# Final RMS norm overlapped with the last MLP product: ones-vector sums of squares, broadcasts in two PSUM banks, and a reordered output tail

A Trainium2 kernel in Tile, reviewed for correctness before it was run.

## The reference

~~~python
import math
import jax, jax.numpy as jnp
from jax import lax
import numpy as np
D_MODEL = 1024
BATCH = 1
SEQ = 1024
DEPTH = 2
N_MEM = 256
A_HEADS = 4
A_QK_DIM = 64
A_V_DIM = 2 * A_QK_DIM
A_QK_COLS = A_HEADS * 2 * A_QK_DIM
A_WIDTH = A_HEADS * A_V_DIM
POOL_WINDOWS = (2, 4, 8, 16)
POOL_GROUPS = len(POOL_WINDOWS)
POOL_GROUP_DIM = (D_MODEL // 2) // POOL_GROUPS
POOL_WIDTH = POOL_GROUPS * POOL_GROUP_DIM
EVEN_IN = 2 * A_QK_COLS + A_WIDTH + POOL_WIDTH
EVEN_MIX = A_WIDTH + POOL_WIDTH
CONV_WIDTH = 3
CONV_DIM = D_MODEL
X_HEADS = 4
X_HEAD_DIM = D_MODEL // X_HEADS
D_FF = 4 * D_MODEL
REL_BUCKETS = 32
REL_MAX_EXACT = REL_BUCKETS // 2
REL_MAX_DIST = 128
Q_BLOCK = 128
N_EVEN = (DEPTH + 1) // 2
N_ODD = DEPTH // 2
EPS = 1e-6
kernel_name = "hybrid_diffattn_pool_shortconv_trunk"
def rms_norm(x, g):
    xf = x.astype(jnp.float32)
    y = xf * lax.rsqrt(jnp.mean(xf * xf, axis=-1, keepdims=True) + EPS)
    return (y * g.astype(jnp.float32)).astype(x.dtype)
def t5_bucket(n):
    small = n < REL_MAX_EXACT
    nf = jnp.maximum(n, 1).astype(jnp.float32)
    large = REL_MAX_EXACT + (jnp.log(nf / REL_MAX_EXACT)
                             / math.log(REL_MAX_DIST / REL_MAX_EXACT)
                             * (REL_BUCKETS - REL_MAX_EXACT)).astype(jnp.int32)
    large = jnp.minimum(large, REL_BUCKETS - 1)
    return jnp.where(small, n, large)
def diff_attention(q1, q2, k1, k2, v, lam, bias_dist):
    B, S = q1.shape[0], q1.shape[1]
    nb = S // Q_BLOCK
    scale = A_QK_DIM ** -0.5
    qb1 = q1.reshape(B, nb, Q_BLOCK, A_HEADS, A_QK_DIM).transpose(1, 0, 2, 3, 4)
    qb2 = q2.reshape(B, nb, Q_BLOCK, A_HEADS, A_QK_DIM).transpose(1, 0, 2, 3, 4)
    starts = jnp.arange(nb, dtype=jnp.int32) * Q_BLOCK
    kpos = jnp.arange(S, dtype=jnp.int32)
    def block(args):
        qa, qc, start = args
        qpos = start + jnp.arange(Q_BLOCK, dtype=jnp.int32)
        dist = qpos[:, None] - kpos[None, :]
        causal = dist >= 0
        bias = bias_dist[:, jnp.clip(dist, 0, S - 1)]
        def probs(q, k):
            s = jnp.einsum('bqhd,bkhd->bhqk', q, k).astype(jnp.float32) * scale + bias
            s = jnp.where(causal, s, -jnp.inf)
            return jax.nn.softmax(s, axis=-1)
        a = probs(qa, k1) - lam * probs(qc, k2)
        return jnp.einsum('bhqk,bkhd->bqhd', a.astype(v.dtype), v)
    out = lax.map(block, (qb1, qb2, starts))
    return out.transpose(1, 0, 2, 3, 4).reshape(B, S, A_HEADS, A_V_DIM)
def multi_scale_pool(u, pool_w, pool_scale):
    B, S = u.shape[0], u.shape[1]
    ug = u.reshape(B, S, POOL_GROUPS, POOL_GROUP_DIM).astype(jnp.float32)
    c = jnp.concatenate([jnp.zeros((B, 1, POOL_GROUPS, POOL_GROUP_DIM), jnp.float32),
                         jnp.cumsum(ug, axis=1)], axis=1)
    t = jnp.arange(S, dtype=jnp.int32)
    pooled = []
    for gi, w in enumerate(POOL_WINDOWS):
        cg = c[:, :, gi]
        cp = jnp.concatenate([jnp.zeros((B, w - 1, POOL_GROUP_DIM), jnp.float32), cg], axis=1)
        win_sum = cg[:, 1:] - cp[:, :S]
        count = jnp.minimum(t + 1, w).astype(jnp.float32)[None, :, None]
        pooled.append(win_sum / count - ug[:, :, gi])
    p = jnp.stack(pooled, axis=2).astype(u.dtype)
    y = jnp.einsum('bsgc,gcd->bsgd', p, pool_w) * pool_scale.reshape(POOL_GROUPS, POOL_GROUP_DIM)
    return y.reshape(B, S, POOL_WIDTH)
def even_mixer(h, w_in, w_out, lq1, lk1, lq2, lk2, subln_g, pool_w, pool_scale,
               bias_dist, lambda_init):
    B, S = h.shape[0], h.shape[1]
    proj = h @ w_in
    q = proj[..., :A_QK_COLS].reshape(B, S, A_HEADS, 2, A_QK_DIM)
    k = proj[..., A_QK_COLS:2 * A_QK_COLS].reshape(B, S, A_HEADS, 2, A_QK_DIM)
    v = proj[..., 2 * A_QK_COLS:2 * A_QK_COLS + A_WIDTH].reshape(B, S, A_HEADS, A_V_DIM)
    u = proj[..., 2 * A_QK_COLS + A_WIDTH:]
    lam = (jnp.exp(jnp.sum(lq1.astype(jnp.float32) * lk1.astype(jnp.float32)))
           - jnp.exp(jnp.sum(lq2.astype(jnp.float32) * lk2.astype(jnp.float32)))
           + lambda_init)
    o = diff_attention(q[..., 0, :], q[..., 1, :], k[..., 0, :], k[..., 1, :], v, lam, bias_dist)
    o = (rms_norm(o, subln_g) * (1.0 - lambda_init)).reshape(B, S, A_WIDTH)
    y = multi_scale_pool(u, pool_w, pool_scale)
    return jnp.concatenate([o, y], axis=-1) @ w_out
def odd_mixer(h, w_in, conv_w, w_out):
    S = h.shape[1]
    proj = h @ w_in
    b_gate = proj[..., :CONV_DIM]
    c_gate = proj[..., CONV_DIM:2 * CONV_DIM]
    z = c_gate * proj[..., 2 * CONV_DIM:]
    zp = jnp.pad(z, ((0, 0), (CONV_WIDTH - 1, 0), (0, 0)))
    y = zp[:, 0:S] * conv_w[0]
    for tap in range(1, CONV_WIDTH):
        y = y + zp[:, tap:tap + S] * conv_w[tap]
    return (b_gate * y) @ w_out
def cross_attention(h, mem_n, wq, wkv, wo):
    B, S = h.shape[0], h.shape[1]
    M = mem_n.shape[1]
    q = (h @ wq).reshape(B, S, X_HEADS, X_HEAD_DIM)
    kv = (mem_n @ wkv).reshape(B, M, 2, X_HEADS, X_HEAD_DIM)
    s = jnp.einsum('bshd,bmhd->bhsm', q, kv[:, :, 0]).astype(jnp.float32) * X_HEAD_DIM ** -0.5
    p = jax.nn.softmax(s, axis=-1)
    o = jnp.einsum('bhsm,bmhd->bshd', p.astype(h.dtype), kv[:, :, 1]).reshape(B, S, D_MODEL)
    return o @ wo
def sq_relu_mlp(h, w1, w2):
    a = jax.nn.relu(h @ w1)
    return (a * a) @ w2
def setup_inputs(seed: int = 0) -> dict:
    key = jax.random.key(seed)
    ks = iter(jax.random.split(key, 32))
    f32 = jnp.float32
    def nrm(shape, scale):
        return jax.random.normal(next(ks), shape, f32) * scale
    def gain(shape):
        return 1.0 + nrm(shape, 0.02)
    return {
        "x": nrm((BATCH, SEQ, D_MODEL), 1.0),
        "mem": nrm((BATCH, N_MEM, D_MODEL), 1.0),
        "rel_bias": nrm((REL_BUCKETS, A_HEADS), 0.5),
        "mem_norm_g": gain((D_MODEL,)),
        "norm_mix_g": gain((DEPTH, D_MODEL)),
        "norm_xattn_g": gain((DEPTH, D_MODEL)),
        "norm_mlp_g": gain((DEPTH, D_MODEL)),
        "final_norm_g": gain((D_MODEL,)),
        "ab_w_in": nrm((N_EVEN, D_MODEL, EVEN_IN), D_MODEL ** -0.5),
        "ab_w_out": nrm((N_EVEN, EVEN_MIX, D_MODEL), EVEN_MIX ** -0.5),
        "lambda_q1": nrm((N_EVEN, A_QK_DIM), 0.1),
        "lambda_k1": nrm((N_EVEN, A_QK_DIM), 0.1),
        "lambda_q2": nrm((N_EVEN, A_QK_DIM), 0.1),
        "lambda_k2": nrm((N_EVEN, A_QK_DIM), 0.1),
        "subln_g": gain((N_EVEN, A_V_DIM)),
        "pool_w": nrm((N_EVEN, POOL_GROUPS, POOL_GROUP_DIM, POOL_GROUP_DIM), POOL_GROUP_DIM ** -0.5),
        "pool_scale": 1.0 + nrm((N_EVEN, POOL_WIDTH), 0.1),
        "conv_w_in": nrm((N_ODD, D_MODEL, 3 * CONV_DIM), D_MODEL ** -0.5),
        "conv_w": nrm((N_ODD, CONV_WIDTH, CONV_DIM), CONV_WIDTH ** -0.5),
        "conv_w_out": nrm((N_ODD, CONV_DIM, D_MODEL), CONV_DIM ** -0.5),
        "xattn_wq": nrm((DEPTH, D_MODEL, D_MODEL), D_MODEL ** -0.5),
        "xattn_wkv": nrm((DEPTH, D_MODEL, 2 * D_MODEL), D_MODEL ** -0.5),
        "xattn_wo": nrm((DEPTH, D_MODEL, D_MODEL), D_MODEL ** -0.5),
        "mlp_w1": nrm((DEPTH, D_MODEL, D_FF), D_MODEL ** -0.5),
        "mlp_w2": nrm((DEPTH, D_FF, D_MODEL), D_FF ** -0.5),
    }
def reference(x, mem, rel_bias, mem_norm_g, norm_mix_g, norm_xattn_g, norm_mlp_g,
              final_norm_g, ab_w_in, ab_w_out, lambda_q1, lambda_k1, lambda_q2,
              lambda_k2, subln_g, pool_w, pool_scale, conv_w_in, conv_w, conv_w_out,
              xattn_wq, xattn_wkv, xattn_wo, mlp_w1, mlp_w2):
    S = x.shape[1]
    buckets = t5_bucket(jnp.arange(S, dtype=jnp.int32))
    bias_dist = rel_bias.astype(jnp.float32)[buckets].T
    mem_n = rms_norm(mem, mem_norm_g)
    h = x
    for l in range(DEPTH):
        i = l // 2
        hn = rms_norm(h, norm_mix_g[l])
        if l % 2 == 0:
            lambda_init = 0.8 - 0.6 * math.exp(-0.3 * l)
            h = h + even_mixer(hn, ab_w_in[i], ab_w_out[i], lambda_q1[i], lambda_k1[i],
                               lambda_q2[i], lambda_k2[i], subln_g[i], pool_w[i],
                               pool_scale[i], bias_dist, lambda_init)
        else:
            h = h + odd_mixer(hn, conv_w_in[i], conv_w[i], conv_w_out[i])
        h = h + cross_attention(rms_norm(h, norm_xattn_g[l]), mem_n,
                                xattn_wq[l], xattn_wkv[l], xattn_wo[l])
        h = h + sq_relu_mlp(rms_norm(h, norm_mlp_g[l]), mlp_w1[l], mlp_w2[l])
    return rms_norm(h, final_norm_g)
_drawn_inputs = setup_inputs
def setup_inputs(seed=0):
    import zlib
    import numpy as np
    out = dict(_drawn_inputs(seed))
    spreads = {}
    factors = {'mem_norm_g': 8.0,
     'norm_xattn_g': 8.0,
     'final_norm_g': 8.275,
     'lambda_q1': 8.0,
     'subln_g': 4.846,
     'norm_mlp_g': 2.817}
    for name, (base, spread) in spreads.items():
        noise = np.random.default_rng([zlib.crc32(name.encode()), seed]).standard_normal(out[name].shape)
        drawn = base * np.exp(spread * noise) if base else spread * noise
        out[name] = __import__('jax').numpy.asarray(drawn.astype(out[name].dtype))
    for name, factor in factors.items():
        out[name] = (out[name] * factor).astype(out[name].dtype)
    return out
~~~

## The kernel before

This version passed the check below.

Parts that the change does not touch are left out, as marked.

~~~python
import math
from contextlib import ExitStack
import numpy as np
import concourse.bass as bass
import concourse.tile as tile
from concourse import mybir
from concourse._compat import with_exitstack
from concourse.masks import make_identity
F32 = mybir.dt.float32
F32R = mybir.dt.float32r
AF = mybir.ActivationFunctionType
ALU = mybir.AluOpType
AX = mybir.AxisListType
P = 128
D = 1024
S = 1024
KT = D // P
M = 256
H = 512
EPS = 1e-6
NEG = -1.0e30
LAMBDA_INIT = 0.8 - 0.6 * math.exp(0.0)
NSLOT = 44
WR = 4
RATE = 1.9
YGAP = 6
GROUPS = (3, 2, 1, 0)
IN_ORDER = {mybir.EngineType.PE, mybir.EngineType.Activation, mybir.EngineType.DVE}
G_MIX, G_X, G_MLP, G_FIN, G_MEM = (0, 8), (16, 24), (32, 40), 48, 56
C_CONV, C_PSC, C_SUB = 64, 88, 92
NVEC = 93
@with_exitstack
def hybrid_trunk(ctx: ExitStack, tc: tile.TileContext, xT, memT, vecs, lams, rel, onehot, negrow, invcnt,
                 w_qk0, w_in, w_out, pool_w, conv_in, conv_out, wq, wkv, wo, w1, w2, out):
    nc = tc.nc
    cp = ctx.enter_context(tc.tile_pool(name="cp", bufs=1))
    sb = ctx.enter_context(tc.tile_pool(name="sb", bufs=1))
    small = ctx.enter_context(tc.tile_pool(name="small", bufs=8))
    pp = ctx.enter_context(tc.tile_pool(name="pp", bufs=2, space=bass.MemoryType.PSUM))
    dp = ctx.enter_context(tc.tile_pool(name="dp", bufs=1, space=bass.MemoryType.DRAM))
    def slot(name, dt=F32, shape=(P, S)):
        return sb.tile(list(shape), dt, tag="A", bufs=NSLOT, name=name)
    def pair(name, shape=(P, S)):
        return slot(f"{name}h", F32R, shape), slot(f"{name}l", F32R, shape)
    def psg(name, shape=(P, S)):
        return pp.tile(list(shape), F32, tag="g", bufs=2, name=name)
    def psb(name, shape=(P, H), tag="b"):
        return pp.tile(list(shape), F32, tag=tag, bufs=2, name=name)
    def f32(t):
        return t.bitcast(F32)
    def half(h):
        return slice(h * H, (h + 1) * H)
    def cut(hi, lo, src, scale=None):
        if scale is None:
            nc.scalar.activation(hi, src, AF.Copy)
            nc.vector.tensor_sub(lo, src, f32(hi))
        else:
            nc.scalar.activation(hi, src, AF.Copy, scale=scale)
            nc.vector.scalar_tensor_tensor(lo, src, scale, f32(hi), op0=ALU.mult, op1=ALU.subtract)
    FLAT = (P, KT, P)
    order = [(FLAT, w_in[8])]
    for h in range(1, 4):
        order.append((FLAT, w_in[12 + GROUPS[h - 1]]))
        order += [(FLAT, w_in[4 * i + h]) for i in range(3)]
    order.append((FLAT, w_in[12 + GROUPS[3]]))
    for l in range(2):
        order += [((P, 2, H), wkv[l, c, kp]) for c in range(4) for kp in range(4)]
# ... lines 68 to 80 left out
    def w_load():
        while state["loaded"] < len(order):
# ... lines 83 to 87 left out
            for i, src in enumerate(srcs):
                raw = sb.tile(list(shape), F32, tag="wr", bufs=WR, name=f"wr{u}_{i}")
                nc.sync.dma_start(raw, src)
                raws[u].append(raw)
            state["held"] += len(srcs)
            state["loaded"] += 1
    def w_cut():
# ... lines 95 to 99 left out
        hi = sb.tile(shape, F32R, tag="wh", bufs=2, name=f"wh{u}_{g}")
        lo = sb.tile(shape, F32R, tag="wl", bufs=2, name=f"wl{u}_{g}")
        done = False
        if len(raw) == 1:
            cut(hi, lo, raw[0])
            done = True
        else:
            a, b = raw[0], raw[1]
            if g == 0 and u in tails:
                t = sb.tile(shape, F32, tag="wt", bufs=1, name=f"wt{u}")
                raw.append(t)
                nc.vector.tensor_add(t[:, 4:], b[:, :4], b[:, 4:])
                nc.vector.tensor_sub(t[:, :4], b[:, :4], a[:, :4])
# ... lines 113 to 115 left out
            elif u in tails:
                if g < 3:
                    cut(hi, lo, raw[g])
                else:
                    cut(hi[:, :4], lo[:, :4], a[:, 4:])
                    done = True
            elif g == 0:
                t = sb.tile(shape, F32, tag="wt", bufs=1, name=f"wt{u}")
                raw.append(t)
                nc.vector.tensor_add(t[:, 4:], b[:, :4], b[:, 4:])
                nc.vector.tensor_sub(t[:, :4], a[:, :4], t[:, 4:])
# ... lines 127 to 133 left out
            else:
                cut(hi[:, :4], lo[:, :4], b[:, 4:])
                done = True
        cuts.append((hi, lo))
        state["group"] += 1
        if done:
# ... lines 140 to 143 left out
    def w_next():
        while len(cuts) < state["used"] + 2 and state["unit"] < len(order):
            w_cut()
        state["used"] += 1
        return cuts[state["used"] - 1]
    class Act:
        def __init__(self):
            self.t = {}
        def part(self, k, i, h):
            return self.t[k][i][:, half(h)]
    class Halves(Act):
        def put(self, name, k, src):
            t = [slot(f"{name}{k}_{h}", F32R) for h in range(2)]
            self.t[k] = t
            for h in range(2):
                cut(t[h][:, :H], t[h][:, H:], src[:, half(h)])
        def part(self, k, i, h):
            return self.t[k][h][:, i * H : (i + 1) * H]
    def steps(outs, w, act, k, ks=KT):
        hi, lo = w
        for wt, i in ((hi, 0), (hi, 1), (lo, 0)):
            for h, ps in outs:
                nc.tensor.matmul(ps, wt[:, k, :], act.part(k, i, h),
                                 start=(k == 0 and wt is hi and i == 0), stop=(k == ks - 1 and wt is lo))
    def gemm(act, name, hooks=None):
        w = w_next()
        ps = psg(name)
        for k in range(KT):
            if hooks and k in hooks:
                hooks[k]()
            steps([(h, ps[:, half(h)]) for h in range(2)], w, act, k)
        return ps
    def gemm_halves(act, name, evac):
        w = w_next()
        for h in range(2):
            ps = psb(f"{name}_{h}", tag="f")
            for k in range(KT):
                steps([(h, ps)], w, act, k)
                yield
            evac(ps, h)
    SPLIT = ((0, 0, 0, True), (0, 1, 1, True), (1, 0, 0, False), (1, 1, 2, True), (2, 0, 0, False), (2, 1, 2, False),
             (3, 0, 0, False))
    ADDS = ([(0, 0)], [(0, 0)], [(0, 1)], [(1, 1)], [(1, 1)], [(0, 1)], [(1, 0)])
    TAIL = ((0, 0, 0, True), (0, 1, 1, True), (1, 0, 0, False), (3, 0, 1, True), (2, 0, 0, False), (1, 1, 2, True),
            (2, 1, 0, True))
    TAIL_ADDS = ([(0, 0)], [(0, 0)], [(0, 1)], [(1, 0)], [(1, 0), (1, 1)], [(1, 1), (0, 1)], [(0, 1)])
    class Split:
        def __init__(self, name):
            self.name, self.g = name, {}
        def group(self, g, j, raw):
            nm = f"{self.name}_{g}_{j}"
            if g < 3:
                self.g[g, j] = pair(nm)
                cut(*self.g[g, j], raw)
            else:
                t = slot(nm, F32R)
                self.g[g, j] = t[:, :H], t[:, H:]
                cut(*self.g[g, j], raw)
        def part(self, g, s, j, i):
            return self.g[g, j][i][:, s * H : (s + 1) * H]
    def combine(r0, r1, t, t4):
        nc.vector.tensor_sub(t[:, H:], r1[:, :H], r0[:, :H])
        nc.vector.tensor_sub(t[:, :H], t[:, H:], r1[:, H:])
        nc.vector.tensor_sub(r1[:, :H], r1[:, :H], r1[:, H:])
        nc.vector.tensor_add(t4, r0[:, H:], t[:, :H])
    def split_gemm(act, name, evac, hooks=None, first=False, tail=False):
        x, yz = psb(f"{name}_x", tag="f"), psg(f"{name}_yz")
        banks = x, yz[:, :H], yz[:, H:]
        ws, seen = [], set()
        nk = KT // 2
        def steps_of(i, ks):
            g, s, b, new = (TAIL if tail else SPLIT)[i]
            w = ws[i // 2]
            for j in ks:
                for n, (a, c) in enumerate(((0, 0), (0, 1), (1, 0))):
                    nc.tensor.matmul(banks[b], w[a][:, 4 * (i % 2) + j, :], act.part(g, s, j, c),
                                     start=(new and j == 0 and n == 0), stop=(j == nk - 1 and n == 2),
                                     skip_group_check=True)
        def out(i):
            with tc.high_priority():
                for n, h in (TAIL_ADDS if tail else ADDS)[i]:
                    evac(n, h, banks[(TAIL if tail else SPLIT)[i][2]], (n, h) not in seen)
                    seen.add((n, h))
        for i in range(7):
            if i % 2 == 0:
                ws.append(w_next())
            for fn in (hooks or {}).get(i, ()):
                fn()
            if first and i < 4:
                if i % 2 == 1:
                    early, late = ((0, 1), (0, 1)) if i == 1 else ((3, 2), (2, 3))
                    for q in early:
                        steps_of(q, range(nk - 1))
                    for q in late:
                        steps_of(q, range(nk - 1, nk))
                        out(q)
            else:
                steps_of(i, range(nk))
                out(i)
    def merged(*hooks):
        return {i: [f for h in hooks for f in h.get(i, ())] for i in range(7)}
    class Norm:
        def __init__(self, name, d=D):
            self.name, self.d, self.acc, self.rps = name, d, {}, {}
            self.ms = small.tile([P, KT], F32, tag="ms", name=f"{name}_ms")
            self.rcol = small.tile([P, KT], F32, tag="rcol", name=f"{name}_rcol")
            self.rbc = None
        def add(self, src, h=None):
            cs = slice(0, S) if h is None else half(h)
            if None not in self.acc:
                self.acc[None] = slot(f"{self.name}_acc")
                nc.scalar.activation(self.acc[None], src, AF.Square)
            else:
                acc, sq = self.acc[None], slot(f"{self.name}_sq")
                nc.scalar.activation(sq[:, cs], src, AF.Square)
                nc.vector.tensor_add(acc[:, cs], acc[:, cs], sq[:, cs])
        def stage1(self, halves=(0, 1)):
            for h in halves:
                acc = self.acc[None]
                ps = psb(f"{self.name}_n{h}", (P, 4, P))
                for i in range(4):
                    c = (4 * h + i) * P
                    nc.tensor.transpose(ps[:, i, :], acc[:, c : c + P], ident)
                nc.vector.tensor_reduce(self.ms[:, 4 * h : 4 * h + 4], ps, axis=AX.X, op=ALU.add)
            cs = slice(4 * halves[0], 4 * halves[-1] + 4)
            nc.vector.tensor_scalar(self.ms[:, cs], self.ms[:, cs], 1.0 / self.d, EPS, op0=ALU.mult, op1=ALU.add)
            nc.gpsimd.tensor_tensor(self.rcol[:, cs], self.ms[:, cs], mhalf[:, cs], op=ALU.pow)
        def stage2(self, halves=(0, 1)):
            if self.rbc is None:
                self.rbc = slot(f"{self.name}_rbc")
            for h in halves:
                ps = psb(f"{self.name}_b{h}", (P, 4, P))
                for i in range(4):
                    j = 4 * h + i
                    nc.tensor.transpose(ps[:, i, :], self.rcol[:, j : j + 1].to_broadcast([P, P]), ident)
                self.rps[h] = ps.rearrange("p a b -> p (a b)")
                nc.scalar.activation(self.rbc[:, half(h)], self.rps[h], AF.Copy)
    ident = cp.tile([P, P], F32, name="ident")
    make_identity(nc, ident)
    mhalf = cp.tile([P, KT], F32, name="mhalf")
    nc.gpsimd.memset(mhalf, -0.5)
    vec = cp.tile([P, NVEC], F32, name="vec")
    warm = cp.tile([P, KT], F32, name="warm")
    nc.scalar.activation(warm, mhalf, AF.Exp)
    def col(c):
        return vec[:, c : c + 1]
    toep = cp.tile([P, 4, 256], F32, name="toep")
    def bias_tile(h):
        bps = psb(f"bps{h}")
        brow = slot(f"brow{h}")
        nc.tensor.matmul(bps[:, :384], relt[:, h : h + 1].to_broadcast([P, P]), oneh[:, :384],
                         start=True, stop=True)
        nc.vector.tensor_add(brow[:, :384], bps[:, :384], oneh[:, 512:896])
        scr = dp.tile([P, 383], F32, name=f"scr{h}")
        nc.sync.dma_start(scr, brow[:, :383])
        sv = scr[:]
        nc.sync.dma_start(toep[:, h, :],
                          bass.AP(tensor=sv.tensor, offset=sv.offset + 127, ap=[[382, P], [1, 256]]))
    X = Act()
    n0 = Norm("n0")
    qk_ps = [psg("q0ps"), psg("k0ps")]
    xs = [slot(f"x{k}") for k in range(KT)]
    w0 = [slot(f"w0_{i}", F32, (P, 4, 256)) for i in range(2)]
    w0p = [pair(f"w0p{i}", (P, 4, 256)) for i in range(2)]
    relt = cp.tile([P, 4], F32, name="relt")
    oneh = slot("oneh")
    lt = cp.tile([P, 4, 64], F32, name="lt")
    icnt = cp.tile([P, 4, 16], F32, name="icnt")
    for k in range(KT):
        nc.sync.dma_start(w0[k // 4][:, k % 4, :], w_qk0[k])
        if k == 0:
            nc.sync.dma_start(vec, vecs)
            for h in range(2):
                nc.sync.dma_start(xs[k][:, half(h)], xT[k][:, half(h)])
        else:
            nc.sync.dma_start(xs[k], xT[k])
        if k == 4:
            nc.sync.dma_start(relt, rel)
            nc.sync.dma_start(oneh[:, :384], onehot)
            nc.sync.dma_start(oneh[:, 512:896], negrow.to_broadcast([P, 384]))
            nc.sync.dma_start(lt, lams.to_broadcast([P, 4, 64]))
    w_load()
    nc.sync.dma_start(icnt, invcnt.to_broadcast([P, 4, 16]))
    ps_raw = slot("ps_raw", F32, (P, 4, P))
    nc.sync.dma_start(ps_raw, pool_w)
    first = tc.manual_schedule(engines=IN_ORDER)
    first.__enter__()
    for k in range(KT):
        X.t[k] = pair(f"X{k}")
        wk = [w0p[k // 4][i][:, k % 4, :] for i in range(2)]
        cut(*wk, w0[k // 4][:, k % 4, :])
        for cs in ([half(0), half(1)] if k == 0 else [slice(0, S)]):
            cut(X.t[k][0][:, cs], X.t[k][1][:, cs], xs[k][:, cs], col(G_MIX[0] + k))
        n0.add(xs[k])
        for j in range(2):
            for a, i in ((0, 0), (0, 1), (1, 0)):
                for h in range(2):
                    nc.tensor.matmul(qk_ps[j][:, half(h)], wk[a][:, j * P : (j + 1) * P], X.part(k, i, h),
                                     start=(k == 0 and a == 0 and i == 0), stop=(k == KT - 1 and a > 0))
        if k >= KT - 2:
            w_cut()
    lp = cp.tile([P, 2, 64], F32, name="lp")
    nc.vector.tensor_mul(lp, lt[:, 0:4:2, :], lt[:, 1:4:2, :])
    ls = cp.tile([P, 2], F32, name="ls")
    nc.vector.tensor_reduce(ls, lp, axis=AX.X, op=ALU.add)
    nc.scalar.activation(ls, ls, AF.Exp)
    nlam = cp.tile([P, 1], F32, name="nlam")
    nc.vector.tensor_sub(nlam, ls[:, 1:2], ls[:, 0:1])
    nc.vector.tensor_scalar_add(nlam, nlam, -LAMBDA_INIT)
    sub_g = cp.tile([P, 1], F32, name="sub_g")
    nc.vector.tensor_scalar_mul(sub_g, col(C_SUB), 1.0 - LAMBDA_INIT)
    def scaled_half(ps, h, scale):
        t = slot("e")[:, :H]
        if scale:
            nc.vector.scalar_tensor_tensor(t, ps, scale, n0.rbc[:, half(h)], op0=ALU.mult, op1=ALU.mult)
        else:
            nc.vector.tensor_mul(t, ps, n0.rbc[:, half(h)])
        return t
    def cut_half(t2, h, t):
        cut(t2[0][:, half(h)], t2[1][:, half(h)], t)
    def q_evac(t2, scale):
        return lambda ps, h: cut_half(t2, h, scaled_half(ps, h, scale))
    def v_evac(t2):
        def run(ps, h):
            t = scaled_half(ps, h, None)
            ps2 = psb("vt", (P, 4, P))
            for i in range(4):
                nc.tensor.transpose(ps2[:, i, :], t[:, i * P : (i + 1) * P], ident)
            cut(t2[0][:, 4 * h : 4 * h + 4, :], t2[1][:, 4 * h : 4 * h + 4, :], ps2)
        return run
    def heads(h):
        return pair(f"q{h}"), pair(f"k{h}"), pair(f"v{h}", (P, KT, P))
    def evacs(qkv):
        return q_evac(qkv[0], 0.125), q_evac(qkv[1], None), v_evac(qkv[2])
    qkv = {0: heads(0)}
    def fill_v0():
        n0.stage1()
        ready, scaled = [], []
        v0 = gemm_halves(X, "v0", lambda ps, h: ready.append((ps, h)))
        for i, _ in enumerate(v0):
            if 1 <= i < 5:
                bias_tile(i - 1)
            if i == 7:
                n0.stage2()
        for h in range(2):
            for j in range(2):
                scaled.append((qkv[0][j], h, scaled_half(qk_ps[j][:, half(h)], h, 0.125 if j == 0 else None)))
                if len(scaled) == 2:
                    cut_half(*scaled.pop(0))
# ... lines 393 to 395 left out
    def fill_qkv(h):
        qkv[h] = heads(h)
        for i, ev in enumerate(evacs(qkv[h])):
            yield from gemm_halves(X, f"qkv{h}_{i}", ev)
    fill_v0()
    first.__exit__(None, None, None)
    pw = pair("pw", (P, 4, P))
    cut(*pw, ps_raw)
    y_t, wait = {}, []
    def soon(n, fn):
        wait.append([n, fn])
    def tock():
        for e in list(wait):
# ... lines 409 to 412 left out
    def fill_u(g):
# ... lines 414 to 416 left out
        def ev(ps, h):
            nc.vector.tensor_mul(u[:, half(h)], ps, n0.rbc[:, half(h)])
        yield from gemm_halves(X, nm, ev)
        cur = {0: u}
        pc = {}
        def level(lvl):
            sh = 1 << lvl
            nxt = slot(f"{nm}_s{lvl}")
            nc.vector.tensor_add(nxt[:, sh:], cur[lvl][:, sh:], cur[lvl][:, : S - sh])
            nc.scalar.activation(nxt[:, :sh], cur[lvl][:, :sh], AF.Copy)
            cur[lvl + 1] = nxt
        def window():
            c, pl = cur[g + 1], slot(f"{nm}_p")
            nc.vector.tensor_mul(c[:, : w - 1], c[:, : w - 1], icnt[:, g, : w - 1])
            nc.vector.scalar_tensor_tensor(pl, c, 1.0 / w, u, op0=ALU.mult, op1=ALU.subtract)
            pc[0], pc[1] = pair(f"{nm}_p")
            cut(pc[0], pc[1], pl)
            soon(8, tail)
        def tail():
            y = slot(f"y{g}")
            y_t[g] = y
            for h in range(2):
                ps2 = psb(f"{nm}_ps2_{h}")
                for n, (a, b) in enumerate(((0, 0), (0, 1), (1, 0))):
                    nc.tensor.matmul(ps2, pw[a][:, g, :], pc[b][:, half(h)], start=(n == 0), stop=(n == 2))
# ... lines 442 to 446 left out
    def attention():
        units = [(h, qi) for h in range(4) for qi in range(KT)]
        st = {}
        def qk(u):
            h, qi = units[u]
            q, k, _ = qkv[h]
            L = (qi + 1) * P
            nm = f"s{h}_{qi}"
            st[u] = dict(negm=small.tile([P, 2], F32, tag="negm", name=f"{nm}_negm"),
                         den=small.tile([P, 2], F32, tag="den", name=f"{nm}_den"),
# ... lines 457 to 469 left out
        def soft(u, m):
            h, qi = units[u]
            L = (qi + 1) * P
# ... lines 473 to 479 left out
        def mix(u):
            h, qi = units[u]
            L = (qi + 1) * P
            s = st[u]
            pr = s["pr"]
            rden = small.tile([P, 2], F32, tag="rden", name=f"rden{u}")
# ... lines 486 to 523 left out
        pend = []
        def later(n, fn):
            pend.append([n, fn])
        def tick():
# ... lines 528 to 577 left out
    def mem_parts():
# ... lines 579 to 589 left out
        def rms():
# ... lines 591 to 594 left out
            ms = small.tile([P, KT], F32, tag="ms", name="mms")
            nc.vector.tensor_reduce(ms[:, :2], ps[:, :2, :], axis=AX.X, op=ALU.add)
            nc.vector.tensor_scalar(ms[:, :2], ms[:, :2], 1.0 / D, EPS, op0=ALU.mult, op1=ALU.add)
            mem["r"] = cp.tile([P, 2], F32, name="rm")
# ... lines 599 to 605 left out
    def fill_kv(l):
        pend = []
        for c in range(4):
# ... lines 609 to 624 left out
            d = dp.tile([P, S], F32, name=f"{nm}_d")
# ... lines 626 to 675 left out
    Y = Halves()
# ... lines 677 to 685 left out
    def h_store(n, t, name):
        hd[n] = dp.tile([P, S], F32, name=f"{name}hd{n}")
        nc.scalar.dma_start(hd[n], t)
    def operand(nx, n, t, g_col, name):
        nx.t[n] = pair(f"{name}_x{n}")
        cut(*nx.t[n], t, col(g_col + n))
    def residual(act, g_col, name, split=False):
        nx, nn = (Split(f"{name}_x") if split else Act()), Norm(name)
        ahead = [h_load(0, name), h_load(1, name)]
# ... lines 695 to 741 left out
    def cross(l, X, nrm, g_next, name):
# ... lines 743 to 750 left out
        rc = small.tile([P, KT], F32, tag="rc16", name=f"{name}_rc16")
        Q = Act()
        def query(p, hooks):
            r = [slot(f"{name}q{p}_r{n}") for n in range(2)]
            for n in range(2):
                Q.t[2 * p + n] = pair(f"{name}q{2 * p + n}")
            def evac(n, h, ps, new):
                q, d = [x[:, half(h)] for x in Q.t[2 * p + n]], r[n][:, half(h)]
                if (n, h) == (1, 0):
# ... lines 760 to 762 left out
                else:
# ... lines 764 to 766 left out
                    elif h == 1:
                        cut(*Q.t[2 * p], r[0])
            split_gemm(X, f"{name}q{p}", evac, hooks, first=(p == 0))
        def divide():
            nc.vector.tensor_scalar_mul(rc, nrm.rcol, 1.0 / 16.0)
        units = [(h, th) for h in range(4) for th in range(2)]
        st, O = {}, {}
# ... lines 774 to 776 left out
        def score(u):
# ... lines 778 to 781 left out
            for i in range(4):
                ti = 4 * th + i
                for d in range(2):
                    for n, (a, b) in enumerate(((0, 0), (0, 1), (1, 0))):
                        nc.tensor.matmul(ps[:, i, :], Q.t[2 * h + d][a][:, ti * P : (ti + 1) * P],
                                         Kp[b][:, 2 * (h % 2) + d, :],
                                         start=(d == 0 and n == 0), stop=(d == 1 and n == 2))
            mx = small.tile([P, 4], F32, tag="mx", name=f"{nm}_mx")
            nc.vector.tensor_reduce(mx, ps, axis=AX.X, op=ALU.max, negate=True)
            nc.vector.tensor_mul(mx, mx, rc[:, 4 * th : 4 * th + 4])
            den = small.tile([P, 4], F32, tag="den4", name=f"{nm}_den")
            pr = slot(f"{nm}_p", F32, (P, 4, M))
            for i in range(4):
                nc.scalar.activation(pr[:, i, :], ps[:, i, :], AF.Exp, bias=mx[:, i : i + 1],
                                     scale=rc[:, 4 * th + i : 4 * th + i + 1], accum_out=den[:, i : i + 1])
            st[u] = pr, den
        def norm_p(u):
            pr, den = st[u]
            rd = small.tile([P, 4], F32, tag="rd4", name=f"{name}rd{u}")
# ... lines 801 to 803 left out
        def turn(u):
            pr, _ = st[u]
            pt = pair(f"{name}pt{u}", (P, 2, H))
            for mb in range(2):
                tp = psb(f"{name}tp{u}_{mb}")
                for i in range(4):
                    nc.tensor.transpose(tp[:, i * P : (i + 1) * P], pr[:, i, mb * P : (mb + 1) * P], ident)
                cut(pt[0][:, mb, :], pt[1][:, mb, :], tp)
            st[u] = pt
        def pv(u):
# ... lines 814 to 816 left out
            for d in range(2):
                po = psb(f"{name}po{u}_{d}", tag="f")
                c0 = (h % 2) * 256 + d * P
                for mb in range(2):
                    for n, (i, j) in enumerate(((0, 0), (0, 1), (1, 0))):
                        nc.tensor.matmul(po, Vp[i][:, mb, c0 : c0 + P], pt[j][:, mb, :],
                                         start=(mb == 0 and n == 0), stop=(mb == 1 and n == 2))
                cut(O[h, th][0][:, d, :], O[h, th][1][:, d, :], po)
        n = len(units)
        for p, hooks in enumerate((merged(X.late, {5: [nrm.stage1]}), {1: [divide]}, {},
                                   {2: [lambda: kv_get(0)], 4: [lambda: kv_get(1)], 6: [lambda: score(0)]})):
            query(p, hooks)
        norm_p(0)
        for u in range(n + 1):
# ... lines 831 to 836 left out
            if u + 1 < n:
                norm_p(u + 1)
        return residual(OA(), g_next, f"{name}o", split=True)
    def with_norm(nrm):
        return [{5: nrm.stage1}, {1: nrm.stage2}]
    def mlp(l, X, nrm, g_next, name):
        gd = {}
        b0 = lambda: nrm.rbc[:, :H].unsqueeze(1).to_broadcast([P, 2, H])
        b1 = lambda: nrm.rbc[:, H:].unsqueeze(1).to_broadcast([P, 2, H])
        def squares(t, b):
            v = t.rearrange("p (a b) -> p a b", a=2)
            nc.vector.scalar_tensor_tensor(v, v, 0.0, b(), op0=ALU.max, op1=ALU.mult)
            nc.scalar.activation(t, t, AF.Square)
        def up(p, hooks):
            nm = f"{name}a{p}"
            r = [slot(f"{nm}_r{h}") for h in range(2)]
            def evac(n, h, ps, new):
                d = r[h][:, n * H : (n + 1) * H]
                if new and (n, h) != (1, 0):
                    nc.scalar.activation(d, ps, AF.Copy)
                elif new:
                    nc.vector.tensor_copy(d, ps)
                else:
                    nc.vector.tensor_add(d, d, ps)
            split_gemm(X, nm, evac, hooks, first=(p == 0))
            x = []
            def sums():
                x.extend(slot(f"{nm}_t{i}") for i in range(2))
                combine(r[0], r[1], x[0], x[1][:, :H])
            def store():
                gd[p] = [dp.tile([P, S if g < 3 else H], F32, name=f"{nm}_d{g}") for g in range(4)]
                for d, t in zip(gd[p], (r[0], x[0], r[1], x[1][:, :H])):
                    nc.scalar.dma_start(d, t)
            return {1: [lambda: squares(r[1], b1)], 2: [lambda: squares(r[0], b0)], 3: [sums], 5: [store]}
        A = [Split(f"{name}A{c}") for c in range(4)]
        raw = {}
        def fetch(c, g, js=range(KT // 2)):
            def run():
                for j in js:
                    t = slot(f"{name}f{c}_{g}_{j}")
                    raw[c, g, j] = t if g < 3 else t[:, :H]
                    nc.sync.dma_start(raw[c, g, j], gd[4 * c + j][g])
            return run
        def ready(c, g, js=range(KT // 2)):
# ... lines 881 to 884 left out
        def prepare(c, left):
# ... lines 886 to 891 left out
            return {0: [ready(c, 1, (3,))], 1: [ready(c, 2, (0,))], 2: [ready(c, 2, (1, 2))],
                    3: [ready(c, 2, (3,))], 4: [ready(c, 3)]} if left == 0 else {}
        rest, ahead = merged(X.late, {5: [nrm.stage1], 6: [nrm.stage2]}), []
        for p in range(2 * KT):
            if p == 2 * KT - 1:
                ahead.extend(h_load(i, f"{name}b0") for i in range(2))
            rest = up(p, merged(rest, prepare(0, 2 * KT - p)))
        late = {5: rest[1], 6: rest[2]}, {2: rest[3], 4: rest[5]}
        rest = {}
        nx, nn = Act(), Norm(f"{name}b")
        fin = g_next is None
        for c in range(4):
            for p in range(KT // 2):
                t, ahead = ahead, []
                tail = fin and c == 3 and p == KT // 2 - 1
                def look():
                    q = (c, p + 1) if p < KT // 2 - 1 else (c + 1, 0)
                    if q[0] < 4:
                        ahead.extend(h_load(2 * q[1] + i, f"{name}b{q[0]}") for i in range(2))
                def squares_of(n, h):
                    return lambda: nn.add(t[n][:, half(h)], h)
                def evac(n, h, ps, new):
                    d = t[n][:, half(h)]
                    nc.vector.tensor_add(d, d, ps)
                todo = [rest, {1: [look]}]
                if p == 0:
                    todo.append(prepare(c, 0))
                elif c < 3:
                    todo.append(prepare(c + 1, KT // 2 - p))
                if c == 0 and p < 2:
                    todo.append(late[p])
                if tail:
                    todo.append({3: [squares_of(0, 0)], 5: [squares_of(1, 0)], 6: [squares_of(1, 1), lambda: nn.stage1((0,))]})
                split_gemm(A[c], f"{name}b{c}_{p}", evac, merged(*todo), tail=tail)
                def keep(t=t, p=p, c=c):
                    for i in range(2):
                        h_store(2 * p + i, t[i], f"{name}b{c}")
                def done(i, t=t, p=p):
                    def run():
                        n = 2 * p + i
                        if fin:
                            hd[n] = t[i]
                        else:
                            operand(nx, n, t[i], g_next, f"{name}b")
                        nn.add(t[i])
                    return run
                if c < 3:
                    rest = {2: [keep]}
                elif tail:
                    hd.update({2 * p + i: t[i] for i in range(2)})
                    squares_of(0, 1)()
                    rest = {}
                else:
                    rest = {1: [done(0)], 2: [done(1)], 4: [] if fin else [keep]}
        for fns in merged(rest).values():
            for fn in fns:
                fn()
        return nx, nn
    def conv_mixer(X, nrm, g_next, name):
        hooks = with_norm(nrm)
        Y = Halves()
        for j in range(KT):
            nm = f"{name}{j}"
            psc = gemm(X, f"{nm}c", hooks.pop(0) if hooks else None)
            cg, z = slot(f"{nm}_cg"), slot(f"{nm}_z")
            if nrm.rbc is not None:
                nc.vector.tensor_mul(cg, psc, nrm.rbc)
            psx = gemm(X, f"{nm}x", hooks.pop(0) if hooks else None)
            if j == 0:
                nc.vector.tensor_mul(cg, psc, nrm.rbc)
            nc.vector.tensor_mul(z, psx, nrm.rbc)
            nc.vector.tensor_mul(z, z, cg)
            y = slot(f"{nm}_y")
            nc.scalar.activation(y, z, AF.Copy, scale=col(C_CONV + 16 + j))
            nc.vector.scalar_tensor_tensor(y[:, 1:], z[:, : S - 1], col(C_CONV + 8 + j), y[:, 1:],
                                           op0=ALU.mult, op1=ALU.add)
            nc.vector.scalar_tensor_tensor(y[:, 2:], z[:, : S - 2], col(C_CONV + j), y[:, 2:],
                                           op0=ALU.mult, op1=ALU.add)
            nc.vector.tensor_mul(y, y, nrm.rbc)
            psb_ = gemm(X, f"{nm}b")
            nc.vector.tensor_mul(y, y, psb_)
            Y.put(f"{nm}g", j, y)
        return residual(Y, g_next, f"{name}o", split=True)
    X, nrm = cross(0, X, nrm, G_MLP[0], "c0")
    X, nrm = mlp(0, X, nrm, G_MIX[1], "m0")
    X, nrm = conv_mixer(X, nrm, G_X[1], "cv")
    X, nrm = cross(1, X, nrm, G_MLP[1], "c1")
    _, fn = mlp(1, X, nrm, None, "m1")
    SHARED = (4, 5)
    def scaled_out(k, h):
        f = hd[k][:, half(h)]
        if k in SHARED:
            nc.gpsimd.tensor_mul(f, f, fn.rbc[:, half(h)])
        else:
            nc.vector.scalar_tensor_tensor(f, f, col(G_FIN + k), fn.rps[h], op0=ALU.mult, op1=ALU.mult)
        (nc.sync if k % 2 else nc.scalar).dma_start(out[k][:, half(h)], f)
    for k in SHARED:
        nc.scalar.activation(hd[k], hd[k], AF.Copy, scale=col(G_FIN + k))
    fn.stage2((0,))
    for k in (4, 0, 1, 2):
        scaled_out(k, 0)
    fn.stage1((1,))
    for k in (3, 6, 7, 5):
        scaled_out(k, 0)
    fn.stage2((1,))
    for k in (4, 0, 1, 2, 5, 3, 6, 7):
        scaled_out(k, 1)
def _layout(inp):
    a = {n: np.asarray(v) for n, v in inp.items()}
    def tiles(w):
        k, n = w.shape[-2:]
        v = w.reshape(w.shape[:-2] + (k // P, P, n // P, P))
        return np.moveaxis(v, (-2, -3, -4), (-4, -3, -2))
    def cols(v):
        return v.reshape(-1, P).T
    g = {}
    g["xT"] = a["x"][0].T.reshape(KT, P, S)
    g["memT"] = a["mem"][0].T.reshape(2, 4, P, M).transpose(0, 2, 1, 3)
    g["vecs"] = np.concatenate(
        [cols(a["norm_mix_g"]), cols(a["norm_xattn_g"]), cols(a["norm_mlp_g"]), cols(a["final_norm_g"]),
         cols(a["mem_norm_g"]), cols(a["conv_w"]), cols(a["pool_scale"]), cols(a["subln_g"])], axis=1)
    g["lams"] = np.stack([a["lambda_q1"][0], a["lambda_k1"][0], a["lambda_q2"][0], a["lambda_k2"][0]])[None]
    g["rel"] = np.concatenate([a["rel_bias"], np.zeros((P - 32, 4), np.float32)])
    n = np.arange(256)
    big = 16 + (np.log(np.maximum(n, 1).astype(np.float32) / 16) / math.log(8.0) * 16).astype(np.int32)
    bucket = np.where(n < 16, n, np.minimum(big, 31))
    oh = np.zeros((P, 384), np.float32)
    j = np.arange(256)
    oh[bucket[255 - j], j] += 1.0
    oh[31, j] -= 1.0
    g["onehot"] = oh
    ng = np.zeros((1, 384), np.float32)
    ng[0, 256:] = NEG
# ... lines 1025 to 1037 left out
    g["wo"] = tiles(a["xattn_wo"])
    halves = [0, 2, 4, 6, 1, 3, 5, 7]
    g["wq"] = tiles(a["xattn_wq"])[..., halves, :]
    g["w1"] = tiles(a["mlp_w1"])[..., halves, :]
    g["w2"] = tiles(a["mlp_w2"].reshape(2, 4, D, D))[..., halves, :]
    names = ("xT memT vecs lams rel onehot negrow invcnt w_qk0 w_in w_out pool_w conv_in conv_out "
             "wq wkv wo w1 w2").split()
    return {n: np.ascontiguousarray(g[n]) for n in names}
def kernel(**inputs):
    import concourse.bacc as _bacc
    from concourse.bass_utils import run_bass_kernel_spmd as _run
    nc = _bacc.Bacc("TRN2", target_bir_lowering=False, num_devices=1, dynamic_dma_scratch_size=1024)
    arrays, args = {}, []
    for name, a in _layout(inputs).items():
        arrays[f"in_{name}_dram"] = a
        args.append(nc.dram_tensor(f"in_{name}_dram", a.shape, mybir.dt.from_np(a.dtype), kind="ExternalInput").ap())
    args.append(nc.dram_tensor("out_0_dram", (KT, P, S), F32, kind="ExternalOutput").ap())
    with tile.TileContext(nc) as tc:
        hybrid_trunk(tc, *args)
    r = _run(nc, [arrays], core_ids=[0])
# ... lines 1058 to 1060 left out
~~~

## The change

The change shortens the end of the kernel, where the final norm waits for the last MLP product. The last block of squares is no longer added into the accumulator on VectorE. TensorE instead sums the accumulator and that block over the features with a ones vector, accumulating both in PSUM, which replaces the transposes and the reduce. The reciprocal root for the first token half is broadcast in the middle of the last product step, into one bank for VectorE and another for ScalarE, and the closing multiplies and stores are reordered and shared with GpSimd.

~~~diff
--- before.py
+++ after.py
@@ -205,17 +205,19 @@
         nc.vector.tensor_sub(t[:, H:], r1[:, :H], r0[:, :H])
         nc.vector.tensor_sub(t[:, :H], t[:, H:], r1[:, H:])
         nc.vector.tensor_sub(r1[:, :H], r1[:, :H], r1[:, H:])
         nc.vector.tensor_add(t4, r0[:, H:], t[:, :H])
-    def split_gemm(act, name, evac, hooks=None, first=False, tail=False):
+    def split_gemm(act, name, evac, hooks=None, first=False, tail=False, middle=None):
         x, yz = psb(f"{name}_x", tag="f"), psg(f"{name}_yz")
         banks = x, yz[:, :H], yz[:, H:]
         ws, seen = [], set()
         nk = KT // 2
         def steps_of(i, ks):
             g, s, b, new = (TAIL if tail else SPLIT)[i]
             w = ws[i // 2]
             for j in ks:
+                if tail and (i, j) == (6, nk // 2):
+                    middle()
                 for n, (a, c) in enumerate(((0, 0), (0, 1), (1, 0))):
                     nc.tensor.matmul(banks[b], w[a][:, 4 * (i % 2) + j, :], act.part(g, s, j, c),
                                      start=(new and j == 0 and n == 0), stop=(j == nk - 1 and n == 2),
                                      skip_group_check=True)
@@ -267,20 +269,33 @@
                 nc.vector.tensor_reduce(self.ms[:, 4 * h : 4 * h + 4], ps, axis=AX.X, op=ALU.add)
             cs = slice(4 * halves[0], 4 * halves[-1] + 4)
             nc.vector.tensor_scalar(self.ms[:, cs], self.ms[:, cs], 1.0 / self.d, EPS, op0=ALU.mult, op1=ALU.add)
             nc.gpsimd.tensor_tensor(self.rcol[:, cs], self.ms[:, cs], mhalf[:, cs], op=ALU.pow)
-        def stage2(self, halves=(0, 1)):
+        def stage1_last(self, h, last):
+            cs = slice(4 * h, 4 * h + 4)
+            ps = psb(f"{self.name}_n{h}", (P, KT))
+            for n, t in enumerate((self.acc[None], last)):
+                for j in range(cs.start, cs.stop):
+                    nc.tensor.matmul(ps[:, j : j + 1], t[:, j * P : (j + 1) * P], ones, start=(n == 0),
+                                     stop=(n == 1), skip_group_check=True)
+            nc.vector.tensor_scalar(self.ms[:, cs], ps[:, cs], 1.0 / self.d, EPS, op0=ALU.mult, op1=ALU.add)
+            nc.gpsimd.tensor_tensor(self.rcol[:, cs], self.ms[:, cs], mhalf[:, cs], op=ALU.pow)
+        def stage2(self, halves=(0, 1), twice=False):
             if self.rbc is None:
                 self.rbc = slot(f"{self.name}_rbc")
             for h in halves:
-                ps = psb(f"{self.name}_b{h}", (P, 4, P))
-                for i in range(4):
-                    j = 4 * h + i
-                    nc.tensor.transpose(ps[:, i, :], self.rcol[:, j : j + 1].to_broadcast([P, P]), ident)
-                self.rps[h] = ps.rearrange("p a b -> p (a b)")
-                nc.scalar.activation(self.rbc[:, half(h)], self.rps[h], AF.Copy)
+                for tag in ("b", "f") if twice else ("b",):
+                    ps = psb(f"{self.name}_{tag}{h}", (P, 4, P), tag=tag)
+                    for i in range(4):
+                        j = 4 * h + i
+                        nc.tensor.transpose(ps[:, i, :], self.rcol[:, j : j + 1].to_broadcast([P, P]), ident)
+                    bank = ps.rearrange("p a b -> p (a b)")
+                    self.rps.setdefault(h, bank)
+                nc.scalar.activation(self.rbc[:, half(h)], bank, AF.Copy)
     ident = cp.tile([P, P], F32, name="ident")
     make_identity(nc, ident)
+    ones = cp.tile([P, 1], F32, name="ones")
+    nc.gpsimd.memset(ones, 1.0)
     mhalf = cp.tile([P, KT], F32, name="mhalf")
     nc.gpsimd.memset(mhalf, -0.5)
     vec = cp.tile([P, NVEC], F32, name="vec")
     warm = cp.tile([P, KT], F32, name="warm")
@@ -920,10 +935,17 @@
                     todo.append(prepare(c + 1, KT // 2 - p))
                 if c == 0 and p < 2:
                     todo.append(late[p])
                 if tail:
-                    todo.append({3: [squares_of(0, 0)], 5: [squares_of(1, 0)], 6: [squares_of(1, 1), lambda: nn.stage1((0,))]})
-                split_gemm(A[c], f"{name}b{c}_{p}", evac, merged(*todo), tail=tail)
+                    hd.update({2 * p + i: t[i] for i in range(2)})
+                    def ends(n, h):
+                        with tc.high_priority():
+                            sq = slot(f"{nn.name}_sq")
+                            nc.scalar.activation(sq[:, half(h)], t[n][:, half(h)], AF.Square)
+                            nn.stage1_last(h, sq)
+                    todo.append({3: [squares_of(0, 0)], 6: [lambda: ends(1, 0), squares_of(1, 1)]})
+                split_gemm(A[c], f"{name}b{c}_{p}", evac, merged(*todo), tail=tail,
+                           middle=lambda: nn.stage2((0,), True))
                 def keep(t=t, p=p, c=c):
                     for i in range(2):
                         h_store(2 * p + i, t[i], f"{name}b{c}")
                 def done(i, t=t, p=p):
@@ -937,10 +959,11 @@
                     return run
                 if c < 3:
                     rest = {2: [keep]}
                 elif tail:
-                    hd.update({2 * p + i: t[i] for i in range(2)})
-                    squares_of(0, 1)()
+                    ends(0, 1)
+                    with tc.high_priority():
+                        nn.stage2((1,), True)
                     rest = {}
                 else:
                     rest = {1: [done(0)], 2: [done(1)], 4: [] if fin else [keep]}
         for fns in merged(rest).values():
@@ -976,26 +999,22 @@
     X, nrm = mlp(0, X, nrm, G_MIX[1], "m0")
     X, nrm = conv_mixer(X, nrm, G_X[1], "cv")
     X, nrm = cross(1, X, nrm, G_MLP[1], "c1")
     _, fn = mlp(1, X, nrm, None, "m1")
-    SHARED = (4, 5)
+    SHARED = (4, 5), (0, 1)
     def scaled_out(k, h):
         f = hd[k][:, half(h)]
-        if k in SHARED:
+        if k in SHARED[h]:
             nc.gpsimd.tensor_mul(f, f, fn.rbc[:, half(h)])
         else:
             nc.vector.scalar_tensor_tensor(f, f, col(G_FIN + k), fn.rps[h], op0=ALU.mult, op1=ALU.mult)
-        (nc.sync if k % 2 else nc.scalar).dma_start(out[k][:, half(h)], f)
-    for k in SHARED:
-        nc.scalar.activation(hd[k], hd[k], AF.Copy, scale=col(G_FIN + k))
-    fn.stage2((0,))
-    for k in (4, 0, 1, 2):
+        (nc.scalar if h and k % 2 == 0 else nc.sync).dma_start(out[k][:, half(h)], f)
+    for h in range(2):
+        for k in SHARED[h]:
+            nc.scalar.activation(hd[k][:, half(h)], hd[k][:, half(h)], AF.Copy, scale=col(G_FIN + k))
+    for k in (4, 0, 1, 2, 5, 3, 7, 6):
         scaled_out(k, 0)
-    fn.stage1((1,))
-    for k in (3, 6, 7, 5):
-        scaled_out(k, 0)
-    fn.stage2((1,))
-    for k in (4, 0, 1, 2, 5, 3, 6, 7):
+    for k in (0, 3, 4, 5, 1, 6, 2, 7):
         scaled_out(k, 1)
 def _layout(inp):
     a = {n: np.asarray(v) for n, v in inp.items()}
     def tiles(w):
~~~

## The check

The check is the build for the chip, then a run in the instruction-level simulator with its race detector on. The run must end, and the outputs must be finite and agree with the reference within bounds. The ways it can end:

A. it passes
B. a data race: two accesses to the same memory (SBUF, PSUM or DRAM) that nothing orders, a PSUM bank conflict among them
C. a semaphore race: a wait that different increments can meet, or an increment or clear that is not ordered with a wait and can change what the wait sees
D. deadlock or hang: instructions wait on each other for ever, whether the build finds the cycle, the simulator stops, or the run times out
E. NaN or inf turns up in an output or on the way
F. wrong values: finite, but they differ from the reference by more than the check allows
G. a read of memory that was never written or still holds another tile's data, or an access out of bounds
H. the build refuses the kernel: no space, an operand or instruction that the hardware rules do not allow, or a check of the builder such as low-precision accumulation
I. the chip stops the program with an error

## The review, before the run

**Completeness of the sums of squares.** In the tail, `t[1]` half 0 is complete after `out(4)`. `t[1]` half 1 is complete after `out(5)`, and `t[0]` half 1 after `out(6)`. Hook 3 adds (0,0) to the accumulator, and hook 6 runs `ends(1, 0)` and `squares_of(1, 1)`. `ends(0, 1)` runs after `split_gemm` returns. Blocks 0 to 5 arrive through `done`, the last two of them in hooks 1 and 2. So `acc` plus `last` covers all eight feature blocks in each half.

**Shape of the new sum.** The lhsT is `t[:, j * P : (j + 1) * P]` and the rhs is `ones`. The output is [128 tokens, 1] per `j`, the same layout `ms` had from transpose and reduce. `ones` is set by a memset. `ps[:, cs]` reads only the four columns that were written, so nothing unwritten is read.

**PSUM accumulation in `stage1_last`: the doubtful place.** One tile `ps = psb(..., (P, KT))` lies in one bank, and the four columns are four accumulation groups in it. The loop has the operand outside and the column inside: `for n, t in enumerate((self.acc[None], last)):` then `for j in range(cs.start, cs.stop):`, with `start=(n == 0)`.

The Trainium skill's PSUM page says a starting matmul clears the written-bits of the whole 2 KiB bank over the quadrants it writes, not just those of its own columns. A later matmul without start overwrites wherever the bit is clear.

For half 0:
- n=0, j=0 writes column 0 and sets its bit.
- n=0, j=1 clears the bank's bits and sets column 1.
- j=2 and j=3 do the same. After n=0 only column 3 has its bit set; the data of columns 0 to 2 is intact but their bits are clear.
- n=1, j=0, 1, 2 find clear bits and overwrite. Only j=3 adds.

Columns 0 to 2 therefore hold the squares of feature block 7 alone. Half 1 goes the same way: columns 4 to 6 hold only block 6, and column 7 is right. For 768 of 1024 tokens, `ms` sums 128 features but is scaled by 1/1024, roughly an eighth of the true value. `rcol` is then about sqrt(8) = 2.8 times too large, and so are those output rows.

`skip_group_check=True` silences the check on such groups but does not change the bits. Elsewhere the code avoids this: `score` finishes each `ps[:, i, :]` before starting the next, and `split_gemm` and `gemm` keep interleaved groups in different banks.

**Bank slots.** Tags g, b and f take 4 + 2 + 2 = 8 banks. Tag b is written in the order n0, b0, n1, b1. n0 and n1 are freed by their `tensor_scalar`, and b0 is held only by the half 0 outputs, which do not depend on b1. Tag f holds the product's `x` and the first broadcast. The second broadcast needs either `x` freed after `out(6)` or the first freed after the `rbc` copy. There is no cycle.

**`middle`.** It fires once, at i=6, j=2 with nk=4. Its transposes go to banks other than `x`, so the open group in `x` keeps its bits.

**`stage2(twice)`.** `setdefault` keeps the b bank for `rps`, and `bank` is the f copy that ScalarE reads. Earlier callers use only tag b, as before.

**Outputs.** Both order lists contain 0 to 7 once. The ScalarE prescale covers exactly the halves that `k in SHARED[h]` sends to GpSimd, so no gain is missed or applied twice. GpSimd reads only SBUF. Tile derives the ordering from tile accesses.

**SBUF slots.** `ends(1, 0)` and `ends(0, 1)` replace the scratch tiles of two `squares_of` calls, so the demand on the 44 slots does not grow.

**Numerics.** The wrong `ms` is positive and finite, so `pow` gives no NaN.

Least trust: the nested loop with `start=(n == 0)` in `stage1_last`.

Chances: A 8%, B 1%, C 1%, D 3%, E 1%, F 82%, G 1%, H 3%, I 0%.
Forecast: F

## The result

The version gave wrong values.

~~~text
output 0 (1, 1024, 1024): relative error 1.591e+00 (under 2e-2 is asked for); farthest at (0, 303, 52): 119.06372833251953 for 36.14396286010742
~~~

## Why

The fault is in `stage1_last`. Its tile `ps = psb(f"{self.name}_n{h}", (P, KT))` lies in one PSUM bank. Each column `ps[:, j : j + 1]` is its own accumulation group of two matmuls, first with `self.acc[None]`, then with `last`.

The loop `for n, t in enumerate((self.acc[None], last)):` stands outside `for j in range(cs.start, cs.stop):`. The four groups are therefore open at once. Each opens with `start=(n == 0)`.

The Trainium skill's page "PSUM — Partial Sum Buffer" says that a starting matmul clears the written-bits of the whole 2 KiB bank in the quadrants it writes, and leaves the data. Each output here covers all 128 partitions, so all four quadrants are cleared.

For half 0, counted out:
- The pass n=0 starts columns 0, 1, 2 and 3 in turn. Each start clears the bits of the columns before it. At the end only column 3 has its bit set.
- The pass n=1 has no start. Columns 0, 1 and 2 find a clear bit, so the product overwrites the sum over seven blocks. Column 3 finds its bit set and adds.

Columns 0 to 2 then hold the squares of feature block 7 only, since `ends(1, 0)` squares `t[1]` with `p` = 3. In half 1 columns 4 to 6 hold only block 6, from `ends(0, 1)`. The scale `1.0 / self.d` still divides by 1024. The mean square comes out near one eighth of its value, and the reciprocal root near sqrt(8) = 2.83 times too large.

The message fits. The farthest element is token 303, and 303 = 2 * 128 + 47, so it belongs to column 2, one of the overwritten ones. The ratio 119.06 / 36.14 is 3.29, whose square is 10.9. By this account block 7 holds about 9.2 % of that token's sum of squares, against 12.5 % for an even share. A farthest element should have a share below the even one.

The size fits as well. Six of eight token blocks too large by 1.83 times themselves give sqrt(0.75) * 1.83 = 1.58 as a relative root-mean-square error, against the 1.591 reported. How the check defines its relative error is not shown, so this agreement is only supporting.

No repair is shown. The smallest one is `start=(n == 0 and j == cs.start)`. The first matmul then clears the bank once, the other three columns find clear bits and overwrite stale data, and every matmul of the second pass adds. Not run.

Swapping the two loops also works by the same rule, because each column is finished before the next start. It would hold the `acc` matmuls of the other three columns back behind the square of the last block. Not run.

By that rule both would cure this fault. `skip_group_check=True` did not keep the partial sums. Whether the builder would have refused the loop without that flag is not run. The `stop` argument does not change which bits are cleared.

Nothing in the message points at the `twice` broadcasts, the new `SHARED` pairs or the reordered stores. The message names one element only. It does not prove that columns 3 and 7 are right, nor that the rest of the change is free of faults.

## On a chip

Yes. The Trainium skill's PSUM page reports as measured on trn2 that a second group's start in the same bank and quadrant makes the first group's next matmul overwrite its partial sum, with no error raised. The chip would return the same kind of wrong rows silently; this kernel was not run on a chip.

## The review in hindsight

The review named the cause and the right letter. The deciding step was to follow the bits column by column: "After n=0 only column 3 has its bit set; the data of columns 0 to 2 is intact but their bits are clear." From that it predicted which token blocks would be wrong and a factor near 2.8. The reported token 303 lies in one of those blocks, and its ratio of 3.29 is of that order.

It also did not take `skip_group_check=True` as a sign that the groups were safe, and it compared the loop with `score`, where each column range is finished before the next one starts. Its other checks (completeness of the blocks, bank slots, output order) are not contradicted by the run. No real flaw shows.

## What to carry to other kernels

When several accumulation groups share one PSUM bank, write down the written-bits after each matmul in issue order. A start clears the bits of the whole bank in its quadrants, so a group still open there loses its partial sum at its next matmul. Look at which loop is outer, and check that each group is finished before the next one starts, or that only the first matmul issued in each bank and quadrant starts and the columns are disjoint. Treat a flag that skips the group check as a place to do this count by hand.
